# A change to a kernel

A Trainium2 kernel in raw Bass. Each change is traced through the code before it is run; then its result is given, and at the end why.

## The inputs

From the reference program:

~~~python
D_MODEL = 1024
BATCH = 1
SEQ = 512
DEPTH = 1
D_MIX = D_MODEL
CONV_CH = D_MIX // 2
CONV_WIDTH = 31
FOX_HEADS = 8
FOX_HEAD_DIM = 64
FOX_WIDTH = FOX_HEADS * FOX_HEAD_DIM
Q_BLOCK = 128
N_MEM = 256
MEM_HEADS = 4
MEM_HEAD_DIM = 128
MEM_INNER = MEM_HEADS * MEM_HEAD_DIM
D_FF = 4 * D_MODEL
EPS = 1e-6
NEG_INF = -1e30
IN_COLS = 2 * CONV_CH + 3 * FOX_WIDTH + FOX_HEADS
DEPTH_2 = 2
N_MIXERS = 2
N_MLA_LAYERS = (DEPTH_2 + 1) // N_MIXERS
N_HYENA_LAYERS = DEPTH_2 // N_MIXERS
MLA_HEADS = 8
QK_NOPE_DIM = 128
QK_ROPE_DIM = 64
V_HEAD_DIM = 128
Q_LORA_RANK = 384
KV_LORA_RANK = 256
MLA_IN_DIM = Q_LORA_RANK + KV_LORA_RANK + QK_ROPE_DIM
ROPE_THETA = 10000.0
HYENA_ORDER = 2
HYENA_EMB_DIM = 33
HYENA_FILTER_WIDTH = 64
HYENA_FAST_DECAY = 0.3
HYENA_SLOW_DECAY = 1.5
HYENA_TARGET = 1e-2
SHORT_CONV_WIDTH = 3
D_FF_2 = 2816
FFN_CONV_WIDTH = 3
NORM_EPS = 1e-5
RMS_EPS = 1e-6
DEEPNORM_ALPHA = (2.0 * DEPTH_2) ** 0.25
DEEPNORM_BETA = (8.0 * DEPTH_2) ** -0.25
def setup_inputs(seed=0):
    out = dict(first_inputs(seed))
    for name, value in second_inputs(seed + 1).items():
        if name != "x":
            out[name + "_2"] = value
    return out
def setup_inputs(seed=0):
    import zlib
    import numpy as np
    out = dict(_drawn_inputs(seed))
    spreads = {}
    factors = {'mla_g_q_2': 8.0,
     'mla_g_kv_2': 8.0,
     'hy_freq_2': 4.566,
     'hy_d_bias_2': 4.884,
     'ln1_b_2': 2.675}
    for name, (base, spread) in spreads.items():
        noise = np.random.default_rng([zlib.crc32(name.encode()), seed]).standard_normal(out[name].shape)
        drawn = base * np.exp(spread * noise) if base else spread * noise
        out[name] = __import__('jax').numpy.asarray(drawn.astype(out[name].dtype))
    for name, factor in factors.items():
        out[name] = (out[name] * factor).astype(out[name].dtype)
    return out
~~~

## The kernel

This version passes the check below. Parts that the changes do not touch are left out, as marked.

~~~python
from contextlib import ExitStack
import numpy as np
import concourse.bass as bass
from concourse import mybir
F = mybir.dt.float32
R = mybir.dt.float32r
I32 = mybir.dt.int32
ALU = mybir.AluOpType
ACT = mybir.ActivationFunctionType
AX = mybir.AxisListType.X
S = 512
D = 1024
ALPHA = float(np.float32((2.0 * 2) ** 0.25))
MAGIC = 12582912.0
TWO_PI = 6.283185307179586
# ... lines 16 to 21 stand in the diff
MLA_SCALE = float(192.0 ** -0.5)
ROOT_D = 1.0 / 32
# ... lines 24 to 31 left out
POFF, _at = {}, 0
for _n, _w in PCOLS:
    POFF[_n] = _at
# ... lines 35 to 43 stand in the diff
    *[("w_mq", i, 2048) for i in range(2)], *[("w_mo", i, 2048) for i in range(2)],
# ... lines 45 to 52 left out
for _o in range(2):
    CHUNKS += [("dft_z", 0, 2048), ("dft_i", 0, 2048)]
CHUNKS += [("hy_o", i, 2048) for i in range(4)]
CHUNKS += [("up2_1", i, 2048) for i in range(22)] + [("down2_1", i, 2048) for i in range(11)]
CH = {}
# ... lines 58 to 64 stand in the diff
        return self
QUIET = Quiet()
class Values:
# ... lines 68 to 71 left out
    def up(self, sem, *names, by=1):
        n = self.count[id(sem)] = self.count.get(id(sem), 0) + by
        for name in names:
            self.value[name] = (sem, n)
        return sem, by
    def now(self, sem):
        return sem, self.count.get(id(sem), 0)
    def at(self, *name):
        if not self.final:
            return None, 0
        return self.value[name]
class Lane:
    def __init__(self, eng):
        self.eng, self.passed = eng, {}
    def wait_ge(self, sem, value):
        if self.eng is None or self.passed.get(id(sem), 0) >= value:
            return
        self.eng.wait_ge(sem, value)
        self.passed[id(sem)] = value
# ... lines 91 to 96 left out
    def mm3(self, out, lh, ll, rh, rl, start, stop, shared=False):
        self.mm(out, ll, rh, start, False, shared)
        self.mm(out, lh, rl, False, False, shared)
        return self.mm(out, lh, rh, False, stop, shared)
    def turn(self, out, src, ident):
        return QUIET if self.eng is None else self.eng.transpose(out, src, ident)
    def act(self, out, src, fn, scale=1.0, bias=0.0, total=None):
        if self.eng is None:
            return QUIET
        if total is not None:
            return self.eng.activation(out, src, fn, bias=bias, scale=scale, accum_out=total)
        if fn == ACT.Copy:
            return self.eng.activation(out, src, fn, scale=scale)
        return self.eng.activation(out, src, fn, scale=scale, bias=bias)
    def copy(self, out, src, scale=1.0):
        return self.act(out, src, ACT.Copy, scale)
    def tt(self, out, a, b, op):
        return QUIET if self.eng is None else self.eng.tensor_tensor(out, a, b, op)
    def ts(self, out, a, s1, s2, o1, o2=None):
        if self.eng is None:
            return QUIET
        if s2 is None:
            return self.eng.tensor_scalar(out, a, s1, None, o1)
        return self.eng.tensor_scalar(out, a, s1, s2, o1, o2)
    def stt(self, out, a, s, b, o1, o2):
        if self.eng is None:
            return QUIET
        return self.eng.scalar_tensor_tensor(out=out, in0=a, scalar=s, in1=b, op0=o1, op1=o2)
    def low(self, out, src, high):
        return self.tt(out, src, high.bitcast(F), ALU.subtract)
# ... lines 127 to 132 left out
    def cast(self, out, src):
        return QUIET if self.eng is None else self.eng.tensor_copy(out, src)
    def dma(self, dst, src):
        return QUIET if self.eng is None else self.eng.dma_start(dst, src)
class Ring:
    def __init__(self, n):
        self.n, self.order, self.slot, self.before = n, [], {}, {}
# ... lines 140 to 142 left out
        self.before[name] = self.order[k - self.n] if k >= self.n else None
# ... lines 144 to 195 left out
def build(nc, t):
    es = ExitStack()
    BASE = 16512
    def sb(name, kb, shape, dt=F):
        return nc.alloc_sbuf_tensor_at(name, shape, dt, offset=BASE + int(kb * 1024))
    def sem(name):
        return es.enter_context(nc.semaphore(name))
    with es:
        psum = [es.enter_context(nc.psum_tensor(f"ps{i}", [128, 512], F)) for i in range(8)]
        acc, act_tile, dve_tile, pool_tile = sem("acc"), sem("act_tile"), sem("dve_tile"), sem("pool_tile")
        w_high, w_low, w_low2 = sem("w_high"), sem("w_low"), sem("w_low2")
        w_land = [sem(f"w_land{i}") for i in range(2)]
        kd_stored = [sem(f"kd_stored{i}") for i in range(16)]
# ... lines 209 to 215 stand in the diff
        V = Values()
        up, at, now = V.up, V.at, V.now
        ring = temporaries()
        bank_of, earlier = {}, {}
        X = sb("X", 0, [128, 8, 512])
# ... lines 221 to 223 left out
        PAR = sb("PAR", 72, [128, NPC])
        IDT = sb("IDT", 75, [128, 128])
        ONE = sb("ONE", 75.5, [128, 128])
        IDR = sb("IDR", 76, [128, 128], R)
        MKR = sb("MKR", 76.5, [128, 128], R)
        SM = sb("SM", 77, [128, 256])
        TMP = [sb(f"TMP{i}", 78 + 2 * i, [128, 512]) for i in range(6)]
        RS, DG = TMP[4], TMP[5]
        A = 90
        FW = sb("FW", A, [64, 4096])
        WPH = sb("WPH", A + 16, [64, 2048], R)
        WPL = sb("WPL", A + 24, [64, 2048], R)
        HPH = sb("HPH", A + 32, [128, 2, 4, 1024], R)
        HPL = sb("HPL", A + 64, [128, 2, 4, 1024], R)
# ... lines 238 to 244 stand in the diff
        QH = sb("QH", A + 32, [128, 4, 512], R)
# ... lines 246 to 325 left out
        def par(name, i=0, p=slice(0, 128)):
            c = POFF[name] + i
            return PAR[p, c:c + 1]
        def bank(*group):
            return psum[bank_of[group]]
        def tmp(*name):
            return TMP[ring.slot[name]]
        def blk(i):
            return slice(128 * i, 128 * i + 128)
# ... lines 335 to 341 stand in the diff
        def turned(j):
            return slice((0, 512, 896)[j], (512, 896, 1280)[j])
        def tensor_program(pe):
            turn, held, tenant, begun = [0], set(), [None] * 8, set()
            def open_bank(*group, hold=False):
# ... lines 347 to 366 left out
            def chunk(n):
                pe.wait_ge(*at("w_high", n))
                pe.wait_ge(*at("w_low", n))
                if n in SHARED:
                    pe.wait_ge(*at("w_low2", n))
                return WH[n % 2], WL[n % 2]
# ... lines 373 to 399 left out
            def gemm(group, chunks, KT, MT, operand, need, after=None, between=None, base=0, head=True):
                def step(ps, m, k, wh, wl):
                    col = (k * MT + m) * 128
                    pe.wait_ge(*at(*need(k)))
                    return pe.mm3(ps[:], wh[:, col:col + 128], wl[:, col:col + 128], *operand(k), k == 0, k == KT - 1)
                for c, n in enumerate(chunks):
                    wh, wl = chunk(n)
# ... lines 407 to 418 left out
                    else:
                        for m in range(MT):
                            g = base + c * MT + m
                            ps = open_bank(group, g)
                            for k in range(KT):
                                ins = step(ps, m, k, wh, wl)
                            ins.then_inc(*up(acc, (group, g), *[("w_used", n)] * (m == MT - 1)))
                            if after:
# ... lines 427 to 435 stand in the diff
                if l == 0:
                    pe.wait_ge(*at("zf"))
                    lhs, rhs = SM[0:33, 0:64], TMP[1][0:33, :]
                else:
                    pe.wait_ge(*at("sin", l - 1))
                    lhs, rhs = SM[0:64, 64 * l:64 * l + 64], TMP[0 if l == 1 else 3][0:64, :]
                pe.mm(ps[0:64, :], lhs, rhs, True, True).then_inc(*up(acc, ("mlp", l)))
            def make_h(sgn, o, c, rb):
                for q in (rb, 2 + rb):
                    ps = open_bank("h", sgn, o, q, c)
                    pe.wait_ge(*at("fh3"))
                    pe.wait_ge(*at("wp", sgn, o, c))
# ... lines 448 to 492 stand in the diff
                if n == 0:
                    ps = open_bank("ft_")
                    pe.wait_ge(*at("fs_"))
# ... lines 496 to 501 stand in the diff
            ps = open_bank("cum")
            pe.wait_ge(*at("lf"))
            pe.wait_ge(*at("tri"))
            for k in range(4):
                ins = pe.mm(ps[0:8, 128 * k:512], SM[:, 128 + 8 * k:136 + 8 * k], DG[:, 0:512 - 128 * k], k == 0, k == 3)
            ins.then_inc(*up(acc, ("cum",)))
            gemm("ag", CH["win_ag"][2:4], 8, 2, feat, lambda k: ("hn", 0, k), base=4, head=False)
            vb = [open_bank("v", b) for b in range(4)]
            for c, n in enumerate(CH["win_v"]):
                wh, wl = chunk(n)
# ... lines 512 to 520 left out
            def qk_tile(n):
                if n >= 8:
                    return
                wh, wl = chunk(CH["win_qk"][n // 2])
                ps = open_bank("qk", n)
                for k in range(8):
                    col = (2 * k + n % 2) * 128
# ... lines 528 to 810 left out
            for o in range(2):
                n = CH["dft_z"][o]
                wh, wl = chunk(n)
                for m in range(4):
                    for part in range(2):
                        odd = 2 * (part ^ (m // 2))
                        for c in range(2):
                            ps = open_bank("zf", o, m, part, c)
                            for kt in range(2):
                                col = kt * 1024 + 256 * m + 128 * part
# ... lines 821 to 827 left out
                wh, wl = chunk(n)
                def istep(m, k):
                    part, mf = k % 2, k // 2
                    h = part ^ (mf // 2)
                    col = 256 * (4 * part + mf)
# ... lines 833 to 852 left out
        def scalar_program(act):
            done = [0]
            def weights(n):
                while done[0] <= min(n, len(CHUNKS) - 1):
                    i = done[0]
                    done[0] += 1
                    cols, s = CHUNKS[i][2], i % 2
                    act.wait_ge(*at("w_land", i))
                    if i >= 2:
                        act.wait_ge(*at("w_used", i - 2))
                    act.copy(WH[s][:, 0:cols], W32[s][:, 0:cols]).then_inc(*up(w_high, ("w_high", i)))
            def out(*names):
# ... lines 865 to 885 stand in the diff
                    act.wait_ge(*at("ht", sgn, o, q, c))
                    if o == 1:
                        act.wait_ge(*at("sp", 0, "s" if sgn else "c", 3, c))
                        if sgn == 0:
                            act.wait_ge(*at("sp", 0, "x", 0, c))
                    high(HPH[:, sgn, q, half(c)], bank("h", sgn, o, q, c)[:], ("hp", sgn, o, q, c))
# ... lines 892 to 950 stand in the diff
                    *out(("root", *sums), ("free", *sums)))
            def roots_next():
# ... lines 953 to 962 stand in the diff
            act.wait_ge(*now(act_tile))
            act.act(e1, e1, ACT.Exp, -1.0).then_inc(*out())
            act.wait_ge(*now(act_tile))
            act.act(e1, e1, ACT.Ln, 1.0, par("one")).then_inc(*out(("ln",)))
            def gate(j):
# ... lines 968 to 976 stand in the diff
            act.wait_ge(*now(act_tile))
# ... lines 978 to 988 stand in the diff
                act.act(VH[:, b, :], bank("v", b)[:], ACT.Identity, SM[:, 4 + b:5 + b]).then_inc(*out(("vv", b, "hi")))
# ... lines 990 to 1043 left out
            for h in range(8):
# ... lines 1045 to 1055 left out
                if h == 7:
                    for j in range(4):
# ... lines 1058 to 1060 left out
                        act.wait_ge(*now(act_tile))
# ... lines 1062 to 1064 left out
                if h == 4:
                    act.wait_ge(*at("mem"))
                    act.act(MSQ[:], MX[:], ACT.Square, ROOT_D).then_inc(*out(("msq",)))
                if h == 5:
                    for j in range(4):
# ... lines 1070 to 1076 stand in the diff
                        act.wait_ge(*at("fo", 6))
                        high(HMH[k], tmp("mn", k)[:, 0:256], ("hm", k))
            mem_k_high(1)
            def y_out(s, name, Y, group, n, *need):
# ... lines 1081 to 1083 left out
                act.copy(Y[:, n, :], bank(group, n)[:]).then_inc(*out(("y", s, n)))
# ... lines 1085 to 1357 left out
        def vector_program(dve):
            taps = [0]
            def out(*names):
                return up(dve_tile, *names)
            def weights(n):
                cols, s = CHUNKS[n][2], n % 2
                h = cols // 2
                dve.wait_ge(*at("w_high", n))
                dve.low(WL[s][:, h:cols], W32[s][:, h:cols], WH[s][:, h:cols]).then_inc(*up(w_low2, ("w_low2", n)))
            def low(dst, src, hi, name, *names):
                dve.wait_ge(*at(*name, "hi"))
                dve.low(dst, src, hi).then_inc(*out(name, *names))
# ... lines 1370 to 1372 left out
            def inverse(sums, slot, names, nb=4):
# ... lines 1374 to 1382 stand in the diff
                dve.ts(kq, arg, 1.0 / TWO_PI, MAGIC, ALU.mult, ALU.add).then_inc(*out())
                dve.wait_ge(*now(dve_tile))
                dve.ts(kq, kq, MAGIC, None, ALU.subtract).then_inc(*out())
                for c in (C1, C2, C3):
                    dve.wait_ge(*now(dve_tile))
                    dve.stt(arg, kq, -c, arg, ALU.mult, ALU.add).then_inc(*out())
# ... lines 1389 to 1400 stand in the diff
                dve.wait_ge(*at("dec"))
                dve.tt(TMP[n % 2][:], bank("h", sgn, o, rb, c)[:], DEC[:, rb, half(c)], ALU.mult).then_inc(*out())
            def h_mirror(n):
                sgn, o, c, rb = UNITS[n]
                b = bank("h", sgn, o, 2 + rb, c)
                dve.wait_ge(*at("h", sgn, o, 2 + rb, c))
                dve.tt(b[:], b[:], DEC[:, 2 + rb, half(c)], ALU.mult).then_inc(*out(("hd", n)))
            def h_sum(n):
                sgn, o, c, rb = UNITS[n]
                dve.wait_ge(*at("hd", n))
                dve.tt(bank("h", sgn, o, rb, c)[:], TMP[n % 2][:], bank("h", sgn, o, 2 + rb, c)[:], ALU.add).then_inc(
                    *out(("ht", sgn, o, rb, c)))
            def h_difference(n):
                sgn, o, c, rb = UNITS[n]
                b = bank("h", sgn, o, 2 + rb, c)
                dve.tt(b[:], TMP[n % 2][:], b[:], ALU.subtract).then_inc(
                    *out(("ht", sgn, o, 2 + rb, c), *[("tf", "fa", n % 2)] * (n >= 14)))
            def h_low(n, d):
                sgn, o, c, rb = UNITS[n]
# ... lines 1420 to 1430 stand in the diff
            for n in range(17):
# ... lines 1432 to 1434 left out
                    h_decay(n)
# ... lines 1436 to 1456 stand in the diff
            dve.tt(FZ[:], bank("f")[0:8, :], RS[0:8, :], ALU.mult).then_inc(*out(("fs_",), ("free", "f")))
            dve.wait_ge(*at("ft_"))
# ... lines 1459 to 1464 stand in the diff
            dve.wait_ge(*at("ln"))
            dve.tt(SM[:, 128:160], SM[:, 96:128], SM[:, 64:96], ALU.subtract).then_inc(*out(("lf",)))
# ... lines 1467 to 1838 left out
            for o in range(2):
                for m in range(4):
                    for c in range(2):
# ... lines 1842 to 1854 left out
                        dve.tt(q[2], pr[:], ki, ALU.mult).then_inc(*out(("free", "zf", o, m, 0, c)))
# ... lines 1856 to 1858 left out
                        dve.tt(q[3], pi[:], kr2, ALU.mult).then_inc(
                            *out(("yi", o, m, c), ("free", "zf", o, m, 1, c), *[("kbu", o, m)] * c))
# ... lines 1861 to 1863 left out
                    y_low(o, k)
# ... lines 1865 to 1870 stand in the diff
                        dve.wait_ge(*at("z2", 0, m))
                    dve.stt(v1, v1, db, ps[:, 0:256], ALU.mult, ALU.add).then_inc(*out())
                    dve.stt(v2, v2, db, ps[:, 0:256], ALU.mult, ALU.add).then_inc(*out())
                    dve.wait_ge(*now(dve_tile))
                    dve.tt(v1, v1, ps[:, 256:512], ALU.add).then_inc(*out())
                    dve.tt(v2, v2, ps[:, 256:512], ALU.subtract).then_inc(*out(("zv", o, m), ("free", "zi", o, m)))
                    if m % 2 == 0:
                        dve.wait_ge(*now(dve_tile))
# ... lines 1879 to 1888 left out
            hy_low(7)
# ... lines 1890 to 1896 stand in the diff
        def pool_program(pool):
            done = [0]
            def weights(n):
                while done[0] <= min(n, len(CHUNKS) - 1):
# ... lines 1901 to 1909 left out
            def out(*names):
                return up(pool_tile, *names)
            def wp(sgn, o, c):
                c0 = 2048 * o + 512 * c
# ... lines 1914 to 1921 stand in the diff
                q = 1024 * sgn + 512 * c
                pool.wait_ge(*at("wp", sgn, o, c, "hi"))
                pool.low(WPL[:, q:q + 512], filter_sum(sgn, o, c), WPH[:, q:q + 512]).then_inc(
                    *out(("wp", sgn, o, c), *[("tf", "fw", c)] * (sgn and o)))
            wp(0, 0, 0)
# ... lines 1927 to 1949 stand in the diff
                        pool.wait_ge(*at(*name, k - 1))
                    pool.wait_ge(*at(*need, 0))
                    pool.wait_ge(*at(*need, k))
# ... lines 1953 to 1974 stand in the diff
                if q > 1:
                    pool.wait_ge(*at("msum", q))
            for j in range(1, 4):
                pool.wait_ge(*at("tap", j, 30))
                if j > 1:
# ... lines 1980 to 1986 stand in the diff
            def squares(s, name, start, end):
                add_up(DG[:], lambda n: tmp(name, n)[:], min(end, 6), ("ysq", s), ("yacc", s), (name,), start)
            def post(s, Y):
                for k in range(2, 8):
                    pool.wait_ge(*at("yn", s, k))
                    pool.tt(X[:, k, :], X[:, k, :], Y[:, k, :], ALU.add).then_inc(*out(("xr", s, k)))
# ... lines 1993 to 2077 left out
        def sync_program(sp):
            def load(name, dst, src):
                sp.dma(dst, src).then_inc(*up(land[name], (name,), by=16))
            def weights(*chunks):
                for n in chunks:
                    name, i, cols = CHUNKS[n]
                    if n >= 2:
                        sp.wait_ge(*at("w_high", n - 2))
                        sp.wait_ge(*at("w_low", n - 2))
                        if n - 2 in SHARED:
                            sp.wait_ge(*at("w_low2", n - 2))
                    sp.dma(W32[n % 2][:, 0:cols], t[name][i]).then_inc(*up(w_land[n % 2], ("w_land", n), by=16))
            turn = [0]
            def store_kd(o, row, nm):
# ... lines 2092 to 2125 stand in the diff
            sp.wait_ge(*at("nlo"))
            sp.wait_ge(*at("qa"))
            sp.wait_ge(*at("ka"))
            for q, (dst, src, row) in enumerate([(QA, CHI, 0), (QA, CLO, 1), (KA, NHI, 2), (KA, NLO, 3)]):
# ... lines 2130 to 2146 stand in the diff
                if o:
                    sp.wait_ge(*at("kbu", 0, 0))
# ... lines 2149 to 2155 stand in the diff
                    elif o:
                        sp.wait_ge(*at("kbu", 0, m + 2))
                    else:
                        sp.wait_ge(*at("xs"))
                    for k in range(36):
                        sp.wait_ge(*at("kd", k))
# ... lines 2162 to 2172 stand in the diff
            for k in range(8):
# ... lines 2174 to 2194 left out
def layout(v):
    f32 = np.float32
    o = {}
    def cut(w, kt, mt):
        K, M = w.shape
        n = M // (128 * mt)
        return np.ascontiguousarray(w.reshape(kt, 128, n, mt * 128).transpose(2, 1, 0, 3).reshape(n, 128, -1))
# ... lines 2202 to 2237 left out
        up = v["ffn_w_up_2"][l]
# ... lines 2239 to 2245 left out
    cr, si = np.cos(ph), -np.sin(ph)
    cr[0, 256:512] = 0.0
    si[0, 0:256] = 0.0
# ... lines 2249 to 2256 stand in the diff
    si[:, 0] = alt[0:256]
    o["dft_z"] = cut(pairs(cr, si).astype(f32), 2, 8)
# ... lines 2259 to 2264 left out
    zf = np.concatenate([ln, np.cos(fr * w), -np.sin(fr * w)], 1)[times]
    o["zfeat"] = np.ascontiguousarray(zf.T.astype(f32))
    dl = np.abs(np.linspace(np.log(0.3) / 1e-2, np.log(1.5) / 1e-2, 1024, dtype=f32))
    dec = np.exp(-ln * dl)[times]
    dec[0] = 0.0
# ... lines 2270 to 2278 left out
    def feat(x):
        return np.ascontiguousarray(x.T.reshape(8, 128, -1).transpose(1, 0, 2))
# ... lines 2281 to 2303 left out
    p[:, POFF["inv"]] = np.tile(inv, 4)
# ... lines 2305 to 2311 left out
def kernel(**inputs):
# ... lines 2313 to 2317 left out
    for name, a in arrays.items():
# ... lines 2319 to 2324 stand in the diff
    got = np.asarray(r.results[0]["out_0"])
    return np.ascontiguousarray(got.transpose(1, 0, 2).reshape(1024, 512).T)[None]
~~~

## The check

Each version is built for the chip and then run in the instruction-level simulator with its race detector on. The run must end, and the outputs must be finite and agree with the reference within bounds. A version can fail by a data race, a semaphore race, a deadlock, NaN or inf, wrong values, a read of memory that it has not written, or a refusal by the build. The simulator fills memory that was never written with NaN and refuses most reads of bytes that still belong to an earlier tile. The race detector takes semaphore waits and drains, with what follows from them, as order. Queue order serves between TensorE's matmuls and transposes, except in the row-tile case below; on another engine it does not order a compute instruction's write after an earlier compute instruction's read, whatever the distance. It also counts as data races, when nothing orders them, two engines on one PSUM bank and 32-partition quadrant, reads included; two matmuls from different row tiles of one tiling mode into one bank and quadrant; and two Pool instructions in which different Q7 cores both read or both write the same 16 partitions, the cores being counted from each operand's start partition. A wait on an engine's compute instruction covers its earlier compute instructions. Most reads of SBUF or PSUM bytes last written under another tensor's name are refused, padding included.

## Change 1, to the kernel above

~~~diff
--- before.py
+++ after.py
@@ -16,6 +16,7 @@
 C1 = 6.28125
 C2 = 0.0019350051879882812
 C3 = TWO_PI - C1 - C2
+TURN = 6.283185
 PI_IN = 3.1415925
 HALF_PI = 1.5707963267948966
 MEM_SCALE = float(128.0 ** -0.5)
@@ -35,9 +36,7 @@
     _at += _w
 NPC = _at
 CHUNKS = [
-    ("dft_c", 0, 1024), ("dft_kx", 0, 256), ("dft_s", 0, 1024),
-    ("dft_c", 0, 1024), ("dft_kx", 0, 256), ("dft_s", 0, 1024),
-    ("win_f", 0, 64), *[("win_ag", i, 2048) for i in range(4)], *[("win_v", i, 2048) for i in range(2)],
+    ("dft_cs", 0, 2048), ("dft_kx", 0, 256), *[("win_ag", i, 2048) for i in range(4)], *[("win_v", i, 2048) for i in range(2)],
     *[("win_qk", i, 2048) for i in range(4)], *[("w_mk", i, 2048) for i in range(2)],
     *[("w_out", i, 2048) for i in range(4)],
     *[("w_mv", i, 2048) for i in range(2)],
@@ -58,7 +57,7 @@
 for _i, (_n, _k, _w) in enumerate(CHUNKS):
     CH.setdefault(_n, []).append(_i)
 PIECES = {CH[_n][-1] + 2 for _n in ("w_out", "w_mo", "w_down", "mla_o", "down2_0", "hy_o")}
-SHARED = {n for n in range(7, len(CHUNKS)) if CHUNKS[n - 1][2] < 1000 or CHUNKS[n][:2] == ("hy_o", 1)}
+SHARED = {n for n in range(1, len(CHUNKS)) if CHUNKS[n - 1][2] < 1000 or CHUNKS[n][:2] == ("hy_o", 1)}
 UNITS = [(sgn, o, c, rb) for o in range(2) for sgn in range(2) for c in range(2) for rb in range(2)]
 class Quiet:
     def then_inc(self, sem, n):
@@ -209,7 +208,8 @@
         kb_land = [sem("kb_land0"), sem("kb_land1")]
         kx_land = sem("kx_land")
         land = {}
-        for name in ("par", "idt", "mk", "zf", "f1", "fw", "dec", "tri", "mem", "pos", "xs", "xl",
+        for name in ("par", "idt", "mk", "zf", "f1", "fw", "dec", "wf", "e0", "e000", "e001", "e010", "e011",
+                     "tri", "mem", "pos", "xs", "xl",
                      *[f"x{k}" for k in range(8)], *[f"aug{q}{g}" for q in range(4) for g in range(2)],
                      *[f"out{k}" for k in range(8)]):
             land[name] = sem("c_" + name)
@@ -238,7 +238,12 @@
         DEC = sb("DEC", A + 96, [128, 4, 1024])
         H3H = sb("H3H", A + 112, [64, 512], R)
         H3L = sb("H3L", A + 114, [64, 512], R)
-        STG = [X[:, k, :] for k in range(8)] + [sb(f"STG{k}", A + 96 + 2 * k, [128, 512])[:] for k in range(8)]
+        STG = [sb(f"STG{k}", 32 + 2 * k if k < 4 else A + 88 + 2 * k, [128, 512])[:] for k in range(12)]
+        F32 = sb("F32", A + 116, [128, 64])
+        FH = sb("FH", A + 116.25, [128, 64], R)
+        FL = sb("FL", A + 116.5, [128, 64], R)
+        E0 = [TMP[4][0:1, :], TMP[5][0:1, :]]
+        EB = sb("EB", 34, [16, 128])
         KD, XD = t["kd"], t["xd"]
         HH = sb("HH", A, [128, 8, 512], R)
         HL = sb("HL", A + 16, [128, 8, 512], R)
@@ -335,7 +340,9 @@
         def half(c):
             return slice(512 * c, 512 * c + 512)
         def filter_sum(sgn, o, c):
-            return TMP[2 + c][0:64, :] if o else X[0:64, (0, 1, 6, 7)[2 * sgn + c], :]
+            return TMP[2 + c][0:64, :] if o or sgn else STG[c][0:64, :]
+        def staged(k):
+            return STG[k % 4 if k < 28 else k - 24]
         def logits(h, i):
             c = 128 if i == 1 else 0
             return bank("fs", h, max(i, 1))[:, c:c + 128 * (i + 1)]
@@ -427,9 +434,6 @@
                                 after(g)
             def feat(k):
                 return HH[:, k, :], HL[:, k, :]
-            pe.wait_ge(*at("ones"))
-            pe.wait_ge(*at("idt"))
-            pe.wait_ge(*at("mkr"))
             for l in range(3):
                 ps = open_bank("mlp", l)
                 pe.wait_ge(*at("f1"))
@@ -448,45 +452,39 @@
                     w = 1024 * sgn + 512 * c
                     pe.mm3(ps[:], H3H[:, blk(q)], H3L[:, blk(q)], WPH[:, w:w + 512], WPL[:, w:w + 512],
                            True, True).then_inc(*up(acc, ("h", sgn, o, q, c)))
-            def make_first(o):
-                ps = open_bank("e0", o)
-                for m in range(8):
-                    pe.wait_ge(*at("wp", 0, o, m // 4))
-                    ins = pe.mm3(ps[:, 2 * m:2 * m + 2], WPH[:, blk(m)], WPL[:, blk(m)], H3H[:, 0:2], H3L[:, 0:2],
-                                 True, True)
-                ins.then_inc(*up(acc, ("e0", o)))
             def spectrum(n, o, kind, part, nm, between=None):
                 wh, wl = chunk(n)
                 for c in range(2):
                     for m in range(nm):
                         ps = open_bank("sp", o, kind, m, c)
                         for kt in range(2):
-                            col = kt * 128 * nm + 128 * m
+                            col = kt * 128 * nm + 128 * m + 1024 * part
                             q = 2 * (part ^ (m // 2)) + kt
                             pe.wait_ge(*at("hp", part, o, q, c))
                             ins = pe.mm3(ps[:], wh[:, col:col + 128], wl[:, col:col + 128], HPH[:, part, q, half(c)],
                                          HPL[:, part, q, half(c)], kt == 0, kt == 1)
-                        last = [("w_used", n)] * (m == nm - 1 and c == 1)
+                        last = [("w_used", n)] * (m == nm - 1 and c == 1 and o == 1 and kind != "c")
                         ins.then_inc(*up(acc, ("sp", o, kind, m, c), *last))
                         if between and m < 2:
                             between(c, m)
             for c in range(2):
                 for rb in range(2):
                     make_h(0, 0, c, rb)
-            make_first(0)
             spectrum(0, 0, "c", 0, 4, lambda c, rb: make_h(1, 0, c, rb))
             spectrum(1, 0, "x", 0, 1)
-            spectrum(2, 0, "s", 1, 4, lambda c, rb: make_h(0, 1, c, rb))
-            make_first(1)
-            spectrum(3, 1, "c", 0, 4, lambda c, rb: make_h(1, 1, c, rb))
-            spectrum(4, 1, "x", 0, 1)
-            spectrum(5, 1, "s", 1, 4)
-            wh, wl = chunk(6)
+            spectrum(0, 0, "s", 1, 4, lambda c, rb: make_h(0, 1, c, rb))
+            spectrum(0, 1, "c", 0, 4, lambda c, rb: make_h(1, 1, c, rb))
+            spectrum(1, 1, "x", 0, 1)
+            spectrum(0, 1, "s", 1, 4)
+            pe.wait_ge(*at("ones"))
+            pe.wait_ge(*at("idt"))
+            pe.wait_ge(*at("mkr"))
+            pe.wait_ge(*at("wf_"))
             ps = open_bank("f")
             for k in range(8):
                 pe.wait_ge(*at("hn", 0, k))
-                ins = pe.mm3(ps[0:8, :], wh[:, 8 * k:8 * k + 8], wl[:, 8 * k:8 * k + 8], *feat(k), k == 0, k == 7)
-            ins.then_inc(*up(acc, ("f",), ("w_used", 6)))
+                ins = pe.mm3(ps[0:8, :], FH[:, 8 * k:8 * k + 8], FL[:, 8 * k:8 * k + 8], *feat(k), k == 0, k == 7)
+            ins.then_inc(*up(acc, ("f",)))
             column_sum([(("xcol",), DG, ("xacc", 7), None, ("xcol",))])
             spread("rs", 0, slot=4)
             def turn_f(n):
@@ -496,6 +494,10 @@
                     for b in range(4):
                         ins = pe.turn(ps[:, 8 * b:8 * b + 8], FZ[:, blk(b)], IDT[0:8, 0:8])
                     ins.then_inc(*up(acc, ("ft_",)))
+                if n == 1:
+                    ps = open_bank("eb")
+                    pe.wait_ge(*at("e0"))
+                    pe.turn(ps[:, 0:16], EB[:], IDT[0:16, 0:16]).then_inc(*up(acc, ("eb",)))
             reserve("co", 0)
             reserve("co", 1)
             gemm("ag", CH["win_ag"][0:2], 8, 2, feat, lambda k: ("hn", 0, k), turn_f)
@@ -865,21 +867,17 @@
                 return up(act_tile, *names)
             def high(dst, src, name, scale=1.0):
                 act.copy(dst, src, scale).then_inc(*out((*name, "hi")))
-            act.wait_ge(*at("idt"))
-            act.copy(IDR[:], IDT[:])
-            act.wait_ge(*at("mk"))
-            act.copy(MKR[:], TMP[0][:, 0:128]).then_inc(*out(("mkr",)))
-            act.wait_ge(*at("par"))
+            act.wait_ge(*at("ones"))
+            act.act(SM[64:128, 255:256], ONE[64:128, 0:1], ACT.Sin)
             def sine(l):
                 a = TMP[3 if l == 1 else 0][0:64, :]
                 act.wait_ge(*at("arg", l))
-                act.act(a, a, ACT.Sin).then_inc(*out(("sin", l)))
+                act.act(a, a, ACT.Sin, -TURN).then_inc(*out(("sin", l)))
             def wp_high(sgn, o, c):
                 q = 1024 * sgn + 512 * c
                 act.wait_ge(*at("wpt", sgn, o, c))
                 if o == 1:
                     act.wait_ge(*at("h", sgn, 0, 3, 1))
-                    act.wait_ge(*at("e0", 0))
                 high(WPH[:, q:q + 512], filter_sum(sgn, o, c), ("wp", sgn, o, c))
             def h_high(sgn, o, c, rb):
                 for q in (rb, 2 + rb):
@@ -892,59 +890,66 @@
             sine(0)
             wp_high(0, 0, 0)
             sine(1)
-            weights(0)
             wp_high(0, 0, 1)
             sine(2)
             act.wait_ge(*at("sin", 2))
             high(H3H[:], TMP[0][0:64, :], ("fh3",))
             wp_high(1, 0, 0)
             wp_high(1, 0, 1)
-            for c in range(2):
-                for rb in range(2):
-                    h_high(0, 0, c, rb)
+            h_high(0, 0, 0, 0)
+            weights(0)
+            h_high(0, 0, 0, 1)
+            act.wait_ge(*at("idt"))
+            act.copy(IDR[:], IDT[:])
+            act.wait_ge(*at("mk"))
+            act.copy(MKR[:], TMP[5][:, 0:128]).then_inc(*out(("mkr",)))
+            h_high(0, 0, 1, 0)
+            weights(1)
+            act.wait_ge(*at("wf"))
+            high(FH[:], F32[:], ("wfh",))
+            h_high(0, 0, 1, 1)
             turn = [0]
             def stage(o, kind, m, c):
                 k = turn[0]
-                s = k % 8 + (8 if k >= 28 else 0)
                 turn[0] += 1
                 act.wait_ge(*at("sp", o, kind, m, c))
-                if 8 <= k < 28:
-                    act.wait_ge(*at("kd", k - 8))
+                if 4 <= k < 28:
+                    act.wait_ge(*at("kd", k - 4))
                 if k == 28:
                     act.wait_ge(*at("ht", 1, 1, 3, 1))
-                act.copy(STG[s], bank("sp", o, kind, m, c)[:]).then_inc(
+                act.copy(staged(k), bank("sp", o, kind, m, c)[:]).then_inc(
                     *out(("stage", k), ("free", "sp", o, kind, m, c)))
             def x_high(k):
+                act.wait_ge(*at("par"))
                 act.wait_ge(*at("x", k))
-                act.wait_ge(*at("sp", 1, "x", 0, 1))
+                act.wait_ge(*at("h", 1, 1, 3, 1))
                 act.act(HH[:, k, :], X[:, k, :], ACT.Identity, par("g_mix_pre", k)).then_inc(*out(("hn", 0, k, "hi")))
                 if ring.before["xs", k] is not None:
                     act.wait_ge(*at("tf", *ring.before["xs", k]))
                 act.act(tmp("xs", k)[:], X[:, k, :], ACT.Square, ROOT_D).then_inc(*out(("xsq", k)))
             for o in range(2):
-                weights(3 * o + 1)
-                if o == 1:
-                    wp_high(1, 1, 0)
-                    wp_high(1, 1, 1)
                 for c in range(2):
                     for m in range(4):
                         stage(o, "c", m, c)
-                        if m % 2:
+                        if m in (0, 2):
                             h_high(1, o, c, m // 2)
-                weights(3 * o + 2)
-                stage(o, "x", 0, 0)
-                stage(o, "x", 0, 1)
-                weights(3 * o + 3)
-                if o == 0:
-                    wp_high(0, 1, 0)
-                    wp_high(0, 1, 1)
+                        if m == 1 and o == 0 and c == 1:
+                            wp_high(0, 1, 0)
+                            wp_high(0, 1, 1)
+                for c in range(2):
+                    stage(o, "x", 0, c)
+                    if o == 1:
+                        x_high(c)
                 for c in range(2):
                     for m in range(4):
                         stage(o, "s", m, c)
-                        if o == 1:
-                            x_high(4 * c + m)
-                        elif m % 2:
+                        if o == 1 and 4 * c + m < 6:
+                            x_high(4 * c + m + 2)
+                        if o == 0 and m in (0, 2):
                             h_high(0, 1, c, m // 2)
+                        if m == 1 and o == 0 and c == 1:
+                            wp_high(1, 1, 0)
+                            wp_high(1, 1, 1)
             def root(sums, slot, eps, nb=4):
                 act.wait_ge(*at(*sums))
                 act.act(SM[:, slot:slot + nb], bank(*sums)[:, 0:nb], ACT.Sqrt, 1.0, par(eps)).then_inc(
@@ -953,10 +958,13 @@
                 act.act(SM[:, 255:256], par("one"), ACT.Sqrt)
             def scale_out(name):
                 act.wait_ge(*at("rs", name))
+                if name == 0:
+                    act.wait_ge(*at("e010"))
                 act.copy(RS[:], bank("rs", name)[:]).then_inc(*out(("rscale", name), ("free", "rs", name)))
+            roots_next()
+            weights(2)
             root(("xcol",), 0, "eps6")
             scale_out(0)
-            weights(7)
             z, e1 = SM[:, 32:64], SM[:, 64:96]
             act.wait_ge(*at("fz"))
             act.act(e1, z, ACT.Abs).then_inc(*out())
@@ -968,9 +976,9 @@
                 act.wait_ge(*at("gz", j))
                 g = tmp("sg", j)[:]
                 act.act(g, g, ACT.Sigmoid).then_inc(*out(("sig", j)))
-            weights(8)
+            weights(3)
             gate(0)
-            weights(9)
+            weights(4)
             gate(1)
             act.wait_ge(*at("cum"))
             high(CHI[:], bank("cum")[0:8, :], ("cum_",))
@@ -978,11 +986,11 @@
             act.copy(NHI[:], CHI[:].bitcast(F), -1.0).then_inc(*out(("nhi",)))
             act.wait_ge(*at("cum_"))
             act.copy(NLO[:], CLO[:].bitcast(F), -1.0).then_inc(*out(("nlo",)))
-            weights(10)
+            weights(5)
             gate(2)
-            weights(11)
+            weights(6)
             gate(3)
-            weights(13)
+            weights(8)
             for b in range(4):
                 act.wait_ge(*at("v", b))
                 act.wait_ge(*at("inv", "xs"))
@@ -1070,7 +1078,7 @@
                         act.wait_ge(*at("xc", j))
                         act.act(CO2[:, j, :], CO[:, j, :], ACT.Square, 512.0 ** -0.5).then_inc(*out(("csq", j)))
                     root(("ms",), 24, "eps6", 2)
-                    weights(18)
+                    weights(13)
                 if h == 6:
                     for k in range(8):
                         act.wait_ge(*at("mnt", k))
@@ -1374,9 +1382,8 @@
                 dve.wait_ge(*at("root", *sums))
                 dve.recip(SM[:, slot + 4:slot + 4 + nb], SM[:, slot:slot + nb]).then_inc(*out(*names))
             dve.fill(ONE[:], 1.0).then_inc(*out(("ones",)))
-            dve.wait_ge(*at("par"))
-            dve.wait_ge(*at("idt"))
-            dve.wait_ge(*at("mkr"))
+            dve.wait_ge(*at("f1"))
+            dve.ts(SM[0:64, 196:197], SM[0:64, 195:196], 1.0 / TWO_PI, None, ALU.mult).then_inc(*out())
             def reduce_angle(arg, P, *names):
                 kq = TMP[4][0:P, :]
                 dve.wait_ge(*now(dve_tile))
@@ -1389,12 +1396,25 @@
                 dve.wait_ge(*now(dve_tile))
                 dve.ts(arg, arg, PI_IN, -PI_IN, ALU.min, ALU.max).then_inc(*out(*names))
             def layer(l):
-                arg = TMP[3 if l == 1 else 0][0:64, :]
-                dve.wait_ge(*at("f1"))
+                arg, kq = TMP[3 if l == 1 else 0][0:64, :], TMP[4][0:64, :]
+                dve.wait_ge(*now(dve_tile))
                 dve.wait_ge(*at("mlp", l))
-                dve.ts(arg, bank("mlp", l)[0:64, :], SM[0:64, 192 + l:193 + l], SM[0:64, 195:196], ALU.add,
+                dve.ts(arg, bank("mlp", l)[0:64, :], SM[0:64, 192 + l:193 + l], SM[0:64, 196:197], ALU.add,
                        ALU.mult).then_inc(*out(("free", "mlp", l)))
-                reduce_angle(arg, 64, ("arg", l))
+                dve.wait_ge(*now(dve_tile))
+                dve.ts(kq, arg, MAGIC, None, ALU.add).then_inc(*out())
+                dve.wait_ge(*now(dve_tile))
+                dve.stt(arg, kq, MAGIC, arg, ALU.subtract, ALU.subtract).then_inc(*out(("arg", l)))
+            def keep_first(n):
+                sgn, o, c, rb = UNITS[n]
+                if sgn or rb:
+                    return
+                if c:
+                    dve.wait_ge(*at("mkr"))
+                if o:
+                    dve.wait_ge(*at(f"e00{c}"))
+                dve.wait_ge(*at("h", 0, o, 0, c))
+                dve.cast(E0[c], bank("h", 0, o, 0, c)[0:1, :]).then_inc(*out(("first", o, c)))
             def h_decay(n):
                 sgn, o, c, rb = UNITS[n]
                 dve.wait_ge(*at("h", sgn, o, rb, c))
@@ -1420,11 +1440,6 @@
                 q = 2 * d + rb
                 low(HPL[:, sgn, q, half(c)], bank("h", sgn, o, q, c)[:], HPH[:, sgn, q, half(c)],
                     ("hp", sgn, o, q, c), ("free", "h", sgn, o, q, c))
-            def d_bias(o):
-                w = POFF["d_bias"] + 8 * o
-                dve.wait_ge(*at("e0", o))
-                dve.tt(SM[:, 232 + 8 * o:240 + 8 * o], bank("e0", o)[:, 0:16:2], PAR[:, w:w + 8], ALU.add).then_inc(
-                    *out(("db", o), ("free", "e0", o)))
             for l in range(3):
                 layer(l)
             low(H3L[:], TMP[0][0:64, :], H3H[:], ("fh3",))
@@ -1436,21 +1451,21 @@
                 if n:
                     h_low(n - 1, 1)
                 if n < 16:
+                    keep_first(n)
                     h_mirror(n)
                     h_sum(n)
                     h_difference(n)
-                if n in (5, 13):
-                    d_bias(n // 8)
+            dve.wait_ge(*at("par"))
             for k in range(8):
                 dve.wait_ge(*at("hn", 0, k, "hi"))
                 dve.stt(HL[:, k, :], X[:, k, :], par("g_mix_pre", k), HH[:, k, :].bitcast(F), ALU.mult,
                         ALU.subtract).then_inc(*out(("hn", 0, k)))
+            weights(2)
             inverse(("xcol",), 0, [("inv", "xs"), ("col", "rs", 0)])
-            for k in range(28, 36):
+            for k in range(24, 36):
                 dve.wait_ge(*at("kd", k))
             dve.wait_ge(*at("sp", 1, "s", 3, 1))
             dve.fill(U[:, :, 0:30], 0.0).then_inc(*out(("u0",)))
-            weights(7)
             bf = PAR[:, POFF["b_forget"]:POFF["b_forget"] + 8]
             dve.wait_ge(*at("f"))
             dve.wait_ge(*at("rscale", 0))
@@ -1459,6 +1474,10 @@
             for b in range(4):
                 ins = dve.tt(SM[:, 32 + 8 * b:40 + 8 * b], bank("ft_")[:, 8 * b:8 * b + 8], bf, ALU.add)
             ins.then_inc(*out(("fz",), ("free", "ft_")))
+            db = POFF["d_bias"]
+            dve.wait_ge(*at("eb"))
+            dve.tt(SM[:, 232:248], bank("eb")[:, 0:16], PAR[:, db:db + 16], ALU.add).then_inc(
+                *out(("bias",), ("free", "eb")))
             dve.wait_ge(*at("fz"))
             dve.ts(SM[:, 96:128], SM[:, 32:64], 0.0, None, ALU.min).then_inc(*out())
             dve.wait_ge(*now(dve_tile))
@@ -1865,6 +1884,7 @@
                 for m in range(8):
                     ps, db = bank("zi", o, m), SM[:, 232 + 8 * o + m:233 + 8 * o + m]
                     v1, v2 = VG[0][:, m, 0:256], VG[0][:, m, 256:512]
+                    dve.wait_ge(*at("bias"))
                     dve.wait_ge(*at("zi", o, m))
                     dve.wait_ge(*at("zs", o, m))
                     if o:
@@ -1890,7 +1910,7 @@
             dve.wait_ge(*at("xl"))
             for n in range(8):
                 if n == 1:
-                    weights(127)
+                    weights(CH["hy_o"][1])
                 deep(2, "ho", n)
             deep_norm(2)
             ffn(1)
@@ -1914,8 +1934,9 @@
                 pool.wait_ge(*at("fw"))
                 if o:
                     pool.wait_ge(*at("fh3"))
-                if o and sgn:
-                    pool.wait_ge(*at("wp", 0, 1, c))
+                    pool.wait_ge(*at("wp", 1 - sgn, sgn, c))
+                if (sgn, o, c) == (1, 0, 1):
+                    pool.wait_ge(*at("mlp", 2))
                 pool.tt(filter_sum(sgn, o, c), FW[:, c0:c0 + 512], FW[:, c0 + 1024:c0 + 1536],
                         ALU.subtract if sgn else ALU.add).then_inc(*out(("wpt", sgn, o, c)))
             def wp_low(sgn, o, c):
@@ -1927,23 +1948,20 @@
             wp(0, 0, 1)
             wp_low(0, 0, 0)
             wp(1, 0, 0)
+            wp_low(0, 0, 1)
             wp(1, 0, 1)
-            wp_low(0, 0, 1)
-            weights(0)
             wp_low(1, 0, 0)
             wp_low(1, 0, 1)
-            weights(2)
-            wp(0, 1, 0)
-            wp(0, 1, 1)
-            wp_low(0, 1, 0)
-            wp_low(0, 1, 1)
-            weights(3)
-            wp(1, 1, 0)
-            wp(1, 1, 1)
-            weights(4)
-            wp_low(1, 1, 0)
-            wp_low(1, 1, 1)
-            weights(6)
+            weights(0)
+            weights(1)
+            pool.wait_ge(*at("wfh", "hi"))
+            pool.low(FL[:], F32[:], FH[:]).then_inc(*out(("wf_",)))
+            for sgn in range(2):
+                for c in range(2):
+                    wp(sgn, 1, c)
+                for c in range(2):
+                    wp_low(sgn, 1, c)
+            pool.wait_ge(*at("e011"))
             def add_up(dst, tile, n, need, name, freed=None, start=1):
                 for k in range(start, n + 1):
                     if k > 1:
@@ -1953,22 +1971,23 @@
                     names = [("tf", *freed, i) for i in ((0, 1) if k == 1 else (k,))] if freed else []
                     pool.tt(dst, tile(0) if k == 1 else dst, tile(k), ALU.add).then_inc(*out((*name, k), *names))
             add_up(DG[:], lambda k: tmp("xs", k)[:], 7, ("xsq",), ("xacc",), ("xs",))
-            weights(8)
+            weights(3)
             def gate(j):
                 pool.wait_ge(*at("sig", j))
                 pool.tt(tmp("sg", j)[:], tmp("sg", j)[:], RS[:], ALU.mult).then_inc(*out(("sgm", j)))
             gate(0)
-            weights(9)
+            weights(4)
             gate(1)
             for k in range(28, 36):
                 pool.wait_ge(*at("kd", k))
+            pool.wait_ge(*at("f"))
             pool.fill(QA[:].bitcast(F), 1.0).then_inc(*out(("qa",)))
             pool.fill(KA[:].bitcast(F), 1.0).then_inc(*out(("ka",)))
-            weights(10)
+            weights(5)
             gate(2)
-            weights(11)
+            weights(6)
             gate(3)
-            weights(17)
+            weights(12)
             pool.wait_ge(*at("msq"))
             for q in (4, 2, 1):
                 pool.tt(MSQ[:, 0:q, :], MSQ[:, 0:q, :], MSQ[:, q:2 * q, :], ALU.add).then_inc(*out(("msum", q)))
@@ -1980,7 +1999,7 @@
                     pool.wait_ge(*at("cacc", j - 1))
                 pool.tt(DG[:], CO[:, 0, :] if j == 1 else DG[:], CO[:, j, :], ALU.add).then_inc(*out(("cacc", j)))
             add_up(CO2[:, 0, :], lambda j: CO2[:, j, :], 3, ("csq",), ("c2acc",))
-            weights(18)
+            weights(13)
             for k in range(8):
                 pool.wait_ge(*at("hm", k, "hi"))
                 pool.low(HML[:, k, :], tmp("mn", k)[:, 0:256], HMH[k]).then_inc(*out(("hm", k), ("tf", "mn", k)))
@@ -2092,34 +2111,43 @@
                 for c in range(2):
                     for m in range(nm):
                         k = turn[0]
-                        s = k % 8 + (8 if k >= 28 else 0)
                         turn[0] += 1
                         sp.wait_ge(*at("stage", k))
-                        sp.dma(KD[o, row + 2 * m, :, half(c)], STG[s]).then_inc(*up(kd_stored[s], ("kd", k), by=16))
+                        sp.dma(KD[o, row + 2 * m, :, half(c)], staged(k)).then_inc(
+                            *up(kd_stored[k % 4 if k < 28 else k - 24], ("kd", k), by=16))
+            def store_first(o):
+                for c in range(2):
+                    sp.wait_ge(*at("first", o, c))
+                    load(f"e0{o}{c}", t["ed"][o:o + 1, half(c)], E0[c])
+            load("f1", SM[0:64, :], t["fsmall"])
+            load("zf", TMP[1][0:33, :], t["zfeat"])
+            load("fw", FW[:], t["fw_out"])
+            load("dec", DEC[:], t["decay"])
+            weights(0)
+            load("idt", IDT[:], t["consts"][:, 0:128])
+            load("mk", TMP[5][:, 0:128], t["consts"][:, 128:256])
             load("par", PAR[:], t["par"])
-            load("idt", IDT[:], t["consts"][:, 0:128])
-            load("mk", TMP[0][:, 0:128], t["consts"][:, 128:256])
-            load("zf", TMP[1][0:33, :], t["zfeat"])
-            load("f1", SM[0:64, :], t["fsmall"])
-            load("fw", FW[:], t["fw_out"])
-            weights(0)
-            load("dec", DEC[:], t["decay"])
-            weights(1, 2, 3)
+            load("wf", F32[:], t["win_f"][0])
+            weights(1)
+            for k in range(8):
+                sp.dma(X[:, k, :], t["xt"][:, k, :]).then_inc(*up(land[f"x{k}"], ("x", k), by=16))
+            store_first(0)
+            weights(2)
             store_kd(0, 0, 4)
-            weights(4)
+            weights(3)
             store_kd(0, 8, 1)
-            weights(5)
             store_kd(0, 1, 4)
-            weights(6)
+            store_first(1)
             store_kd(1, 0, 4)
-            weights(7)
             store_kd(1, 8, 1)
-            weights(8)
-            for k in range(8):
-                sp.wait_ge(*at("kd", 20 + (k - 20) % 8))
-                sp.dma(X[:, k, :], t["xt"][:, k, :]).then_inc(*up(land[f"x{k}"], ("x", k), by=16))
             store_kd(1, 1, 4)
-            weights(9, 10, 11)
+            weights(4, 5, 6)
+            for o in range(2):
+                for c in range(2):
+                    sp.wait_ge(*at(f"e0{o}{c}"))
+            for k in range(24, 28):
+                sp.wait_ge(*at("kd", k))
+            load("e0", EB[:], t["ed"].rearrange("o (m p) -> (o m) p", p=128))
             sp.wait_ge(*at("rs", 0))
             load("tri", DG[:], t["consts"][:, 256:768])
             sp.wait_ge(*at("nhi"))
@@ -2130,17 +2158,17 @@
                 for g in range(2):
                     sp.dma(dst[row:row + 97:32, g, :].bitcast(F), src[4 * g:4 * g + 4, :].bitcast(F)).then_inc(
                         *up(land[f"aug{q}{g}"], ("aug", q, g), by=16))
-            weights(*range(12, 20))
+            weights(*range(7, 15))
             sp.wait_ge(*at("qk", 7))
             load("mem", MX[:], t["memt"])
-            weights(*range(20, 65))
+            weights(*range(15, 60))
             sp.wait_ge(*at("rps", 3))
             load("pos", POSI[:], t["pos"])
-            weights(*range(65, 114))
+            weights(*range(60, 109))
             for k in range(8):
                 sp.wait_ge(*at("x1", 1, k))
             load("xs", XD, X[:])
-            weights(*range(114, 125))
+            weights(*range(109, 120))
             for o in range(2):
                 for i in (22, 23):
                     sp.wait_ge(*at("hyu", i))
@@ -2149,7 +2177,7 @@
                 for k in (8, 9, 26, 27)[2 * o:2 * o + 2]:
                     sp.wait_ge(*at("kd", k))
                 sp.dma(KX[:], KD[o, 8]).then_inc(*up(kx_land, ("kx", o), by=16))
-                weights(125 + 2 * o)
+                weights(120 + 2 * o)
                 for m in range(4):
                     if m >= 2:
                         sp.wait_ge(*at("kbu", o, m - 2))
@@ -2162,11 +2190,11 @@
                     sp.dma(KB[m % 2][:].rearrange("p (a c) -> p a c", a=2),
                            KD[o, 2 * m:2 * m + 2].rearrange("a p c -> p a c")).then_inc(
                         *up(kb_land[m % 2], ("kb", o, m), by=16))
-                weights(126 + 2 * o)
+                weights(121 + 2 * o)
             sp.wait_ge(*at("kbu", 1, 2))
             sp.wait_ge(*at("kbu", 1, 3))
             load("xl", X[:], XD)
-            weights(*range(129, len(CHUNKS)))
+            weights(*range(124, len(CHUNKS)))
             for k in range(8):
                 sp.wait_ge(*at("x1", 3, k))
                 load(f"out{k}", t["out"][:, k, :], X[:, k, :])
@@ -2249,8 +2277,7 @@
     alt = (-1.0) ** tt_
     crx = cr[:, 0:128].copy()
     crx[:, 0] = alt[fold]
-    o["dft_c"] = cut(cr.astype(f32), 2, 4)
-    o["dft_s"] = cut(si.astype(f32), 2, 4)
+    o["dft_cs"] = np.concatenate([cut(cr.astype(f32), 2, 4), cut(si.astype(f32), 2, 4)], 2)
     o["dft_kx"] = cut(crx.astype(f32), 2, 1)
     ph = (np.outer(2 * tt_[0:256] + 1, fq) % 2048) * (2 * np.pi / 2048)
     cr, si = np.cos(ph), -np.sin(ph)
@@ -2319,6 +2346,7 @@
         t[name] = nc.dram_tensor(f"in_{name}", a.shape, mybir.dt.from_np(a.dtype), kind="ExternalInput").ap()
     t["out"] = nc.dram_tensor("out_0", (128, 8, 512), F, kind="ExternalOutput").ap()
     t["kd"] = nc.dram_tensor("kd", (2, 9, 128, 1024), F, kind="Internal").ap()
+    t["ed"] = nc.dram_tensor("ed", (2, 1024), F, kind="Internal").ap()
     t["xd"] = nc.dram_tensor("xd", (128, 8, 512), F, kind="Internal").ap()
     build(nc, t)
     r = _run(nc, [{f"in_{n}": a for n, a in arrays.items()}], core_ids=[0])
~~~

### Trace

1. Hunks in order.
 - TURN is added.
 - CHUNKS: seven leading chunks become two (`dft_cs` 2048, `dft_kx` 256), so later indices drop by 5. SHARED starts at 1.
 - New land semaphores wf, e0, e000 to e011.
 - STG becomes 12 tiles (32..40 KB and A+96..A+112). New F32/FH/FL at A+116, E0 in row 0 of TMP4/TMP5, EB at 34.
 - `filter_sum` moves to STG/TMP2/TMP3; `staged` is new.
 - PE: `make_first` goes, one resident DFT chunk is used, the forget matmul reads FH/FL, and the `eb` transpose is added in `turn_f`.
 - ACT: Sin with scale -TURN, staging order, `x_high` earlier, weights renumbered.
 - DVE: `layer` works in turns, `keep_first` is added, `bias` is made from `eb`.
 - Pool: order and waits. Sync: load order, `store_first`, the `e0` load.
 - Host: `dft_cs`, DRAM `ed`.

2. Sine. DVE forms arg = (x+b)·f/2π, kq = arg+MAGIC, then (kq-MAGIC)-arg, each behind `now(dve_tile)`. ACT takes Sin(-TURN·that), which is sin of 2π times the fraction. The largest magnitude is 0.5·6.283185 = 3.1415925, below π. SM column 196 is written after `f1` lands and is awaited at the top of `layer`. Closed by `stt(arg, kq, MAGIC, arg, ALU.subtract, ALU.subtract)`.

3. The dummy Sin writes SM[64:128,255], while the `f1` load covers partitions 0:64, so they are disjoint. ONE is awaited. Later ACT self-waits (`sin 2`) cover it before `roots_next`. Closed.

4. Filter sums. (0,0,c) use STG0/1 and (1,0,c) use TMP2/TMP3. TMP3 is the layer 1 argument, read by matmul mlp 2; does Pool overwrite it early? `(sgn, o, c) == (1, 0, 1)` waits `mlp 2`, so no. For o=1, `wp(1 - sgn, sgn, c)` gives wp(1,0,c) at sgn 0 and wp(0,1,c) at sgn 1, the preceding tenant each time, and its low had waited on ACT's high. Closed.

5. Resident chunk 0. WH[0] must survive until the last "s" of o=1. `w_used 0` is raised only for o==1 and kind "s", and `w_used 1` for o==1 and kind "x". ACT `weights(2)` waits on the first and `weights(3)` on the second. Columns: part 1 adds 1024, matching the concatenation on axis 2 of two 1024-wide halves. Chunk 2 is SHARED because chunk 1 has 256 columns; DVE `weights(2)` supplies `w_low2`. Closed.

6. Staging. k runs 0..17 for o=0 and 18..35 for o=1. k=0..27 use slots k%4, and ACT waits `kd k-4`. k=28 goes to STG4 over DEC after `ht 1 1 3 1`, DEC's last reader. k=35 is slot 11. Semaphore slots match the tiles. STG0/1 as filter sums were read before the first spectrum, through the `wp` waits. Closed.

7. `keep_first`. It acts at n=0, 2, 8, 10. It reads row 0 of the q=0 bank before `h_sum` writes it; `h_sum` waits `hd n`, a later DVE instruction, which covers the read. E0[1] waits `mkr`, after ACT read TMP5. At o=1 it waits e000/e001. TMP4 is rewritten as RS only after `e010`, and DG by Pool after `e011`. Row 0 is the undecayed time 0 that `make_first` computed. EB row 8o+m transposes to column 8o+m, matching SM 232+8o+m. Closed.

8. `x_high` writes HH over FW after `h 1 1 3 1`, the last filter matmul, by which time Pool has read FW. HL over WPH/WPL follows. X is no longer a staging area, so its early load is harmless. FH/FL end at 16512 + 206.75·1024 = 228224 bytes, below 229376. The tenants of 32..40 KB and A+116 are in left-out lines, so no finding rests there.

9. Does the new `e0` load fit the order of the queues? Sync issues `weights(4, 5, 6)`, then waits e000..e011 and kd 24..27, then `load("e0", EB[:], ...)`. For each n >= 2 its `weights` waits `w_high n-2` and `w_low n-2`:
 - n=4 waits for chunk 2. ACT does it in `weights(2)`, before the root. Passes.
 - n=5 waits for chunk 3. ACT does it in `weights(3)`, after the `fz` and `ln` chain. `fz` comes from `ft_`, transposed at n==0. Passes.
 - n=6 waits for chunk 4. ACT does it in `weights(4)`.

10. Where does ACT stand before chunk 4? The order is `weights(3)`, `gate(0)`, `weights(4)`, `gate(1)`. `weights(3)` stops at index 3, since the loop runs while `done[0] <= min(n, ...)`. `gate(0)` opens with `act.wait_ge(*at("gz", j))`. Pool's `weights(4)` also follows its own `gate(0)`, which waits `sig 0`. So `w_high 4` and `w_low 4` both need `gz 0`.

11. Who raises `gz 0`? ACT's `gate` only waits on it, and no printed ACT line raises it. It is the input of the sigmoid, taken from an "ag" product in PSUM, which Pool cannot read according to the Trainium skill's PSUM page; that leaves DVE. The raising line is left out, but the DVE stretch up to `lf` is printed apart from short fragments (a definition and part of the unit loop, both before any "ag" product exists). The gate input therefore comes after `lf` in DVE's queue.

12. What stands before it in that queue? After `fz` DVE runs
 `dve.wait_ge(*at("eb"))`
 then the bias add, then the `min`, then waits `ln`, then `lf`. The Trainium skill's tensor engine page gives VectorE a strict FIFO queue, so `gz 0` cannot pass the `eb` wait.

13. Who raises `eb`? PE in `turn_f` at n == 1, after `pe.wait_ge(*at("e0"))`. `e0` is the Sync load of step 9, behind chunk 6. The cycle is: Sync waits `w_high 4`; ACT, before raising it, waits `gz 0`; DVE, before raising that, waits `eb`; PE, before raising that, waits `e0`; Sync has not issued `e0`. Could buffering break it? Chunk 6 uses W32[0], and the wait on chunk 4 is unconditional for n >= 2. `Lane.passed` skips only values already waited for, and Sync has passed only chunk 3. The cycle stands whatever the timing.

14. Was it there before? The old `weights(9, 10, 11)` had the same structure, but what followed was `tri`, which the printed DVE code needs for nothing ahead of the gates: PE waits `tri` at `cum`, after the first ag gemm. The old `d_bias` waited only on a matmul. The new `eb` wait closes the loop.

15. Remaining places: DVE's `weights(CH["hy_o"][1])` and the other renumberings all shift by 5 (125 to 120, 129 to 124). `bias` is awaited before the final use. Nothing there fails earlier.

16. Weighing: the filter, spectrum and norm phases trace cleanly. The first fault met is the four-queue cycle through `e0`, `eb`, `gz 0` and `w_high 4`, present on every schedule. The forecast is that the run stops in a deadlock around the first ag chunks.

Verdict before the run: it deadlocks (chance of passing: 6 in 100).

### Result

The version deadlocked.

~~~text
DeadlockException: Deadlock detected!
simulate(): machine quiescent with 13 timeline(s) still parked — deadlock:
  Core 0: SP waits for ACT, ACT waits for DVE, DVE waits for PE, PE waits for SP.
  Core 0: SP is stuck at I-319 (EventSemaphore, just before kernel.py:135): w_high (Sem104) is 4 and must be >= 5. ACT I-1904 (Activation, kernel.py:108) would add 1, but comes 2 instructions after I-1901, where ACT is stuck; 153 more instructions would add to it.
  Core 0: ACT is stuck at I-1901 (Activation, kernel.py:109): dve_tile (Sem102) is 124 and must be >= 128. DVE I-4076 (TensorTensor, kernel.py:113) would add 1, but DVE is stuck at it; 1529 more instructions would add to it.
  Core 0: DVE is stuck at I-4076 (TensorTensor, kernel.py:1
~~~

## Trying a fix

Step 13 found it: SP's `w_high` 4, needing 5, is chunk 4's copy, requested by `weights(4, 5, 6)` for chunk 6. ACT's `dve_tile` 128 is likely `gz 0`; DVE, at 124, likely stops at the bias add. The message is cut there. Loading `e0` first breaks the cycle.

~~~diff
--- before.py
+++ after.py
@@ -2142,5 +2142,4 @@
             store_kd(1, 8, 1)
             store_kd(1, 1, 4)
-            weights(4, 5, 6)
             for o in range(2):
                 for c in range(2):
@@ -2149,4 +2148,5 @@
                 sp.wait_ge(*at("kd", k))
             load("e0", EB[:], t["ed"].rearrange("o (m p) -> (o m) p", p=128))
+            weights(4, 5, 6)
             sp.wait_ge(*at("rs", 0))
             load("tri", DG[:], t["consts"][:, 256:768])
~~~

The load now waits only for DMAs already issued: the four `e0` stores and `kd` 24 to 27. None needs chunk 4, so PE can raise `eb`, DVE can go on to `gz 0`, and ACT can copy chunk 4. `EB` still follows the last store from its staging tile. The risk is a hidden overlap of `EB` with a later tenant in left-out lines, or a wrong value after the old stop. Passing is likely. Chance of passing: 80 in 100.

The patched version passed the check.

The run confirms that the `e0` load placed ahead of `weights(4, 5, 6)` ends the deadlock and that the check finds no second fault; the patched version was not run on a chip. The patch cures the fault and keeps every part of the change. It gives up the issue of chunks 4 and 5 ahead of the `e0` waits, though only chunk 6 closed the cycle. That `gz 0` comes from DVE rests on left-out lines.

## Why change 1 failed

Each queue carries out its waits in order, so a load may not stand behind a wait whose release depends on that load. Before the change, the first-row product went from PE to DVE through PSUM, with no store and load between. The Trainium skill's "Debugging Trainium Hangs" names an unsatisfiable set of semaphore waits as a cause of hangs, so a chip would hang too (not run).

The trace in hindsight. The trace found the real cause. Step 13 decided it, and steps 9 to 12, which supplied the edges, hold. Step 11 inferred from left-out lines that DVE raises `gz 0`; the message, in which ACT waits on `dve_tile`, agrees with that. Step 8 left the other tenants of 32 to 40 KB and A+116 open, and step 15 took the left-out chunk list on trust. The patched version keeps those lines, so the check found no fault in them. Step 6 slips where it calls `ht 1 1 3 1` the last reader of `DEC`: that reader is `h_mirror`, an earlier DVE instruction, which the wait covers. The trace named no second fault.

To carry over. When a change adds a load that another engine waits for, follow every wait ahead of the load on its own queue, those of prefetches included. See whether the release of any of them stands, directly or through other queues, behind something that needs the new load.
